# A change to a kernel

A Trainium2 kernel in Tile. Each change is traced through the code before it is run; then its result is given, and at the end why.

## The inputs

From the reference program:

~~~python
D_MODEL = 1024
BATCH = 1
SEQ = 512
DEPTH = 2
CHUNK = 64
N_META = 16
META_PAD = CHUNK - N_META
D_FF = 2816
LN_EPS = 1e-5
DEEPNORM_ALPHA = (2.0 * DEPTH) ** 0.25
DEEPNORM_BETA = (8.0 * DEPTH) ** -0.25
GDN_HEADS = 4
GDN_DK = 128
GDN_DV = 128
GDN_CONV = 4
RWKV_HEADS = 4
RWKV_HEAD = 64
RWKV_DECAY_RANK = 32
RWKV_A_RANK = 32
RWKV_GATE_RANK = 64
RWKV_LNX_EPS = 64e-5
RET_HEADS = 4
RET_DK = 32
RET_DV = 64
ROPE_BASE = 10000.0
D_A = GDN_HEADS * GDN_DV
D_B = RWKV_HEADS * RWKV_HEAD
D_C = RET_HEADS * RET_DV
D_MIX = D_A + D_B + D_C
GDN_QKV = 2 * GDN_HEADS * GDN_DK + GDN_HEADS * GDN_DV
D_A_IN = GDN_QKV + D_A + 2 * GDN_HEADS
D_B_IN = 3 * D_B + RWKV_DECAY_RANK + RWKV_A_RANK + RWKV_GATE_RANK
D_C_IN = 2 * RET_HEADS * RET_DK + 2 * D_C
D_IN = D_A_IN + D_B_IN + D_C_IN
GDN_SPLITS = (GDN_QKV, GDN_QKV + D_A, GDN_QKV + D_A + GDN_HEADS)
RET_SPLITS = (RET_HEADS * RET_DK, 2 * RET_HEADS * RET_DK, 2 * RET_HEADS * RET_DK + D_C)
~~~

The reference program's inputs, by name, type and shape:

~~~text
x: float32 [1, 512, 1024]
meta_tokens: float32 [16, 1024]
ln_g: float32 [2, 3, 1024]
ln_b: float32 [2, 3, 1024]
w_ff1_in: float32 [2, 1024, 5632]
w_ff1_out: float32 [2, 2816, 1024]
w_ff2_in: float32 [2, 1024, 5632]
w_ff2_out: float32 [2, 2816, 1024]
w_in: float32 [2, 1024, 3720]
w_out: float32 [2, 1024, 1024]
gdn_conv_w: float32 [2, 4, 1536]
gdn_a_log: float32 [2, 4]
gdn_dt_bias: float32 [2, 4]
gdn_norm_w: float32 [2, 128]
rwkv_mu: float32 [2, 896]
rwkv_w0: float32 [2, 256]
rwkv_w_up: float32 [2, 32, 256]
rwkv_a0: float32 [2, 256]
rwkv_a_up: float32 [2, 32, 256]
rwkv_g_up: float32 [2, 64, 256]
rwkv_k_k: float32 [2, 256]
rwkv_k_a: float32 [2, 256]
rwkv_r_k: float32 [2, 4, 64]
rwkv_lnx_g: float32 [2, 256]
rwkv_lnx_b: float32 [2, 256]
ret_norm_g: float32 [2, 256]
ret_norm_b: float32 [2, 256]
~~~

## The kernel

This version passes the check below. Parts that the changes do not touch are left out, as marked.

~~~python
import math
from contextlib import ExitStack
import numpy as np
import concourse.bass as bass
import concourse.tile as tile
from concourse import mybir
from concourse._compat import with_exitstack
F32 = mybir.dt.float32
F32R = mybir.dt.float32r
I32 = mybir.dt.int32
AF = mybir.ActivationFunctionType
ALU = mybir.AluOpType
PSUM = bass.MemoryType.PSUM
DRAM = bass.MemoryType.DRAM
L = 2
T = 528
NMAX = 272
NH = (272, 256)
T0 = (0, 272)
NF = 22
GROUPS = ((0, 8), (8, 8), (16, 6))
ALPHA = (2.0 * L) ** 0.25
LN_EPS = 1e-5
SUPERS = (
# ... lines 25 to 27 left out
LEVELS = (1, 2, 4, 8, 16, 32)
DECAY = -0.5 * math.exp(-0.5)
_C = {}
# ... lines 31 to 36 left out
_P = {}
_n = 0
for _name, _w in (("lng", 24), ("lnb", 24), ("conv", 48), ("mu", 7), ("a0", 2), ("kk", 2), ("ka", 2), ("rk", 2),
                  ("lxg", 2), ("lxb", 2), ("rg", 2), ("rb", 2), ("nw", 1), ("dt", 4), ("al", 4)):
    _P[_name] = (_n, _n + _w)
    _n += _w
NPAR = _n
def bc(ap, axis, shape):
    return ap.unsqueeze(axis).to_broadcast(list(shape))
@with_exitstack
def body(ctx, tc, xT, w1i, w1o, w2i, w2o, win, wba, wout, par, wsm, wupx, cst, tab, out):
    nc = tc.nc
# ... lines 49 to 55 stand in the diff
    wk = ctx.enter_context(tc.tile_pool(name="work", bufs=1))
# ... lines 57 to 64 stand in the diff
        return wk.tile([128, *shape], dt, tag="W1", name=name, bufs=NW1)
    def WS(*shape, dt=F32, name="ws"):
# ... lines 67 to 72 stand in the diff
    nc.sync.dma_start(out=C, in_=cst)
    cs = {k: C[:, a:b] for k, (a, b) in _C.items()}
    lvl = cs["lvl"].rearrange("p (l i) -> p l i", l=6)
    lvl0 = cs["lvl0"].rearrange("p (l i) -> p l i", l=4)
    onesm = cp.tile([128, 128], F32, name="onesm")
# ... lines 78 to 80 left out
    def tt(e, o, a, b, op):
        e.tensor_tensor(out=o, in0=a, in1=b, op=op)
    def stt(o, a, s, b, op0, op1):
        V.scalar_tensor_tensor(out=o, in0=a, scalar=s, in1=b, op0=op0, op1=op1)
# ... lines 85 to 89 left out
    def act(o, a, f, **kw):
        A.activation(out=o, in_=a, func=f, **kw)
    def mm(o, l, r, start=True, stop=True):
        PE.matmul(o, lhsT=l, rhs=r, start=start, stop=stop)
# ... lines 94 to 98 left out
        for _ in range(3):
# ... lines 100 to 103 left out
    def split(hi, lo, x, e=V):
        act(hi, x, AF.Copy)
        tt(e, lo, x, hi.bitcast(F32), ALU.subtract)
    def load_w(src, nk):
        raw = wr.tile([128, 1024], F32, tag="raw", name="raw")
        nc.sync.dma_start(out=raw[:, : nk * 128], in_=src)
        w = wh.tile([128, 2, 8, 128], F32R, tag="whl", name="whl")
        r3 = raw.rearrange("p (k c) -> p k c", k=8)
        for a in range(0, nk, 4):
            b = min(nk, a + 4)
            split(w[:, 0, a:b], w[:, 1, a:b], r3[:, a:b])
        return w
    def mm3(ps, w, x, nk, m=128):
        n = ps.shape[-1]
# ... lines 118 to 145 stand in the diff
        for k in range(0, 8, 2):
            tt(V, hv[:, k: k + 2], hv[:, k: k + 2], bc(pm[:, :n], 1, (128, 2, n)), ALU.subtract)
            if k == 0:
                act(sq, hv[:, k: k + 2], AF.Square)
            else:
                s1 = W2(2, n, name="sq")
                act(s1, hv[:, k: k + 2], AF.Square)
                tt(V, sq, sq, s1, ALU.add)
        tt(V, sq[:, 0], sq[:, 0], sq[:, 1], ALU.add)
        chunks = [(s, min(128, n - s)) for s in range(0, n, 128)]
        pv = bank(psB, "pvar")
# ... lines 157 to 165 left out
        rs = rsqrt(v, len(chunks))
        pb = bank(psB, "prs")
        for i, (s, w) in enumerate(chunks):
            d = W1(128, name="diag")
            ts(V, d[:w, :w], cs["id"][:w, :w], rs[:w, i: i + 1], ALU.mult)
            mm(pb[:, s: s + w], ones[:w], d[:w, :w])
        if not last:
            hl = new_hl(hf)
        g0, b0 = _P["lng"][0] + 8 * j, _P["lnb"][0] + 8 * j
        P = S["par"]
        for k in range(0, 8, 2):
            tt(V, hv[:, k: k + 2], hv[:, k: k + 2], bc(pb[:, :n], 1, (128, 2, n)), ALU.mult)
# ... lines 178 to 184 stand in the diff
    def ff_units(l, wi, wo, j, last=False):
        units = []
        def gate(f, fi):
            def run(hf, w):
                n = NH[hf]
                ps = bank(psA, "gate")[:, :n]
                mm3(ps, w, S["hl", hf], 8)
                t = WS(n, name="tanh")
                act(t, ps, AF.Tanh, scale=0.5)
                m = WS(n, name="m")
                stt(m, t, 1.0, ps, ALU.add, ALU.mult)
                S["m", hf] = m
            return (wi[l, 2 * f], 8, run)
        def up(f, fi):
# ... lines 199 to 221 stand in the diff
            for fi in range(gk):
                units.append(gate(k0 + fi, fi))
                units.append(up(k0 + fi, fi))
            for m in range(8):
                units.append(outu(k0, gk, m, k0 + gk == NF))
        units.append((None, 0, lambda hf, w: layer_norm(hf, l, j, last)))
        return units
    def out_units(l):
# ... lines 230 to 241 stand in the diff
    def run_joint(units, lag):
        ws = {}
        for i in range(len(units) + lag):
            if i < len(units):
                src, nk, fn = units[i]
                ws[i] = load_w(src, nk) if src is not None else None
                fn(0, ws[i])
            if i >= lag:
                fn = units[i - lag][2]
                fn(1, ws.pop(i - lag))
    def run_half(units, hf):
        for src, nk, fn in units:
            fn(hf, load_w(src, nk) if src is not None else None)
    def silu2(dst, x, n, src=None):
# ... lines 256 to 275 stand in the diff
                n = NH[hf]
                ps = bank(psA, "ba")[:8, :n]
                mm3(ps, S["wba"], S["hl", hf], 8, m=8)
                t = WS(n, name="baT")
                act(t[:8], ps, AF.Copy)
                gdn_gates(hf, t)
            return (None, 0, run)
        def conv(i):
            def run(hf, w):
                n = NH[hf]
                ps = bank(psA, "qkv")[:, :n]
                mm3(ps, w, S["hl", hf], 8)
                p = WS(n + 3, name="pc")
                act(p[:, 3:], ps, AF.Copy)
                if hf == 0:
                    G.memset(p[:, 0:3], 0.0)
                    hq = wk.tile([128, 3], F32, tag="halo", name="halo", bufs=4)
                    G.tensor_copy(hq, p[:, n: n + 3])
                    halo[i] = hq
                else:
                    G.tensor_copy(p[:, 0:3], halo.pop(i))
                c = WS(n, name="conv")
                c0 = _P["conv"][0] + 4 * i
# ... lines 299 to 314 stand in the diff
                n = NH[hf]
                ps = bank(psA, "rw")[:, :n]
                mm3(ps, w, S["hl", hf], 8)
                p = WS(n + 1, name="pr")
                act(p[:, 1:], ps, AF.Copy)
                if hf == 0:
                    G.memset(p[:, 0:1], 0.0)
                    hq = wk.tile([128, 3], F32, tag="halo", name="halo", bufs=4)
                    G.tensor_copy(hq[:, 0:1], p[:, n: n + 1])
# ... lines 324 to 361 stand in the diff
                n = NH[hf]
                ps = bank(psA, "z")[:, :n]
# ... lines 364 to 372 stand in the diff
        units += [rw(i) for i in range(7)]
# ... lines 374 to 423 stand in the diff
    def gdn_gates(hf, baT):
        P = S["par"]
        sup = SUPERS[hf]
        ns = len(sup)
        N4 = ns * 4
# ... lines 429 to 431 left out
        pt = bank(psB, "pba")
        for i, (s, n, _, _, _) in enumerate(sup):
# ... lines 434 to 440 left out
        V.reciprocal(out=beta, in_=beta)
# ... lines 442 to 445 left out
        act(e, e, AF.Exp, scale=-1.0)
        ts(V, s_, e, 2.0, ALU.add)
        V.reciprocal(out=s_, in_=s_)
# ... lines 449 to 457 left out
        tt(V, v4(g), v4(ax), bc(S["nega"], 1, (128, ns, 4)), ALU.mult)
        pg = bank(psB, "pg")
        mm(pg[:, :N4], cs["u2"], g)
        Gt = wk.tile([128, 32], F32, tag="G", name="G", bufs=2)
        V.tensor_copy(Gt[:, :N4], pg[:, :N4])
        V.tensor_copy(Gt[:, 16: 16 + N4], g)
        S["beta", hf] = v4(beta)
        S["G", hf] = v4(Gt[:, :N4])
# ... lines 466 to 473 stand in the diff
            return ap.rearrange("p (h i) -> p h i", h=4)
        gU = W2(4, n, name="gU")
        tt(G, gU[:n], bc(cs["u2"][:n, :n], 1, (n, 4, n)), bc(g, 2, (n, 4, n)), ALU.mult)
        pG = bank(psB, "pG")[:, : 4 * n].rearrange("p (h i) -> p h i", h=4)
        mm(pG, ones[:n], gU[:n])
        eG = W2(4, n, name="eG")
        act(eG, pG, AF.Exp)
        dec = W1(4, Cn, name="dec")
# ... lines 482 to 489 left out
        keT = qeT = None
        qeT = W2(4, n, name="qeT")
        tt(G, qeT, qk[:, :, 1, s: s + n], eG, ALU.mult)
        if S.get("Sg") is not None:
            keT = W2(4, n, name="keT")
            tt(G, keT, qk[:, :, 0, s: s + n], eG, ALU.mult)
        gl = wk.tile([128, 2, 4], F32, tag="gl", name="gl", bufs=2)
        for c in range(nch):
            G.tensor_copy(gl[:, c], eG[:, :, c * Cn + Cn - 1])
        nk, nq = TI(4, "nk"), TI(4, "nq")
# ... lines 500 to 508 left out
        ts(V, nk[:n], nk[:n], 4e-6, ALU.add)
        ts(V, nq[:n], nq[:n], 4e-6, ALU.add, 1e-5 * 128, ALU.mult)
        rk = rsqrt(nk[:n], 4, n)
        sk, D = TI(4, "sk"), TI(4, "D")
        stt(sk[:n], nk[:n], 0.5, rk, ALU.mult, ALU.mult)
        tt(V, D[:n], rk, rk, ALU.mult)
        tt(V, D[:n], D[:n], beta, ALU.mult)
        kd = W2(4, 128, name="kd")
# ... lines 517 to 523 stand in the diff
        for h in range(4):
            for c in range(nch):
                cc = slice(s + c * Cn, s + c * Cn + Cn)
                mm(pA[ro(c): ro(c) + Cn, h], qk[:, h, 0, cc], qk[:, h, :, cc])
        dD, M, qd = W1(4, Cn, name="dD"), W1(4, Cn, name="M"), W1(4, Cn, name="qd")
# ... lines 529 to 536 stand in the diff
        vh = W2(4, 128, name="vh")
        for c in range(nch):
            r = slice(64 * c, 64 * c + Cn)
            cc = slice(c * Cn, c * Cn + Cn)
            Sg = S.get("Sg")
            R = d["vs"]
            if Sg is not None:
                pks = bank(psB, "pks").rearrange("p (h d) -> p h d", h=4)
                for h in range(4):
                    mm(pks[r, h], d["keT"][:, h, cc], Sg[:, h])
                tt(V, R[r], R[r], pks[r], ALU.subtract)
                Sd = W2(4, 128, name="Sd")
                tt(G, Sd, Sg, bc(d["gl"][:, c], 2, (128, 4, 128)), ALU.mult)
            pvh = bank(psB, "pvh").rearrange("p (h d) -> p h d", h=4)
            for h in range(4):
                mm(pvh[r, h], d["X"][r, h], R[r, h])
            tt(V, vh[r], pvh[r], bc(d["D"][r], 2, (Cn, 4, 128)), ALU.mult)
            pS = bank(psB, "pS").rearrange("p (h d) -> p h d", h=4)
            for h in range(4):
                mm(pS[:, h], d["kd"][r, h], vh[r, h])
            for h in range(4):
                if Sg is not None:
                    mm(po[r, h], d["qeT"][:, h, cc], Sg[:, h], True, False)
                mm(po[r, h], d["qd"][r, h], vh[r, h], Sg is None, True)
            S2 = st.tile([128, 4, 128], F32, tag="Sg", name="Sg")
            if Sg is not None:
                tt(V, S2, Sd, pS, ALU.add)
            else:
                act(S2, pS, AF.Copy)
            S["Sg"] = S2
        ss = TI(4, "ss")
        jk = W2(512, name="junk")
        for h in range(4):
            act(jk[:n, 128 * h: 128 * h + 128], po[:n, h], AF.Square, accum_out=ss[:n, h: h + 1])
        stt(ss[:n], ss[:n], 1.0 / 128, d["nq"][:n], ALU.mult, ALU.add)
        rs = rsqrt(ss[:n], 4, n)
        on = W2(4, 128, name="on")
        tt(V, on[:n], po[:n], bc(rs, 2, (n, 4, 128)), ALU.mult)
        return on
    def gdn_post(hf, si, on):
        s, n, _, _, _ = SUPERS[hf][si]
        pt = bank(psB, "pot")[:, : 4 * n].rearrange("p (h t) -> p h t", h=4)
# ... lines 579 to 587 stand in the diff
        for h in range(4):
            V.bn_stats(out=s6[:n, h], in_=py[:n, h])
        me, df, va = TI(4, "me"), TI(4, "df"), TI(4, "va")
        tt(V, me[:n], s6[:n, :, 1], s6[:n, :, 4], ALU.add)
        ts(V, me[:n], me[:n], 0.5, ALU.mult)
        tt(V, df[:n], s6[:n, :, 1], s6[:n, :, 4], ALU.subtract)
        tt(V, va[:n], s6[:n, :, 2], s6[:n, :, 5], ALU.add)
        stt(df[:n], df[:n], 0.25, df[:n], ALU.mult, ALU.mult)
        stt(va[:n], va[:n], 1.0 / 64, df[:n], ALU.mult, ALU.add)
        ts(V, va[:n], va[:n], eps, ALU.add)
        rs = rsqrt(va[:n], 4, n)
        yn = W1(4, 64, name="yn")
        tt(V, yn[:n], py[:n], bc(me[:n], 2, (n, 4, 64)), ALU.subtract)
        tt(V, yn[:n], yn[:n], bc(rs, 2, (n, 4, 64)), ALU.mult)
        return yn
# ... lines 603 to 609 stand in the diff
        def pc(ap):
            return ap.rearrange("p j (c t) -> p j c t", c=nch)
        def two(name, wide=n):
            return W1(2, wide, name=name)
        xw = WS(n, name="xw")
        act(xw[:32], x1[:32], AF.Tanh)
        G.memset(xw[32:33], 1.0)
        pw = bank(psB, "pw")
# ... lines 618 to 628 left out
        act(iP, pL, AF.Exp, scale=-DECAY)
# ... lines 630 to 640 left out
        pn = bank(psB, "pn")[:, : 2 * n].rearrange("p (j t) -> p j t", j=2)
        mm(pn, cs["b2"], sq)
        rec = sq
        ts(V, rec, pn, 2.0, ALU.mult, 2e-6, ALU.add)
        V.reciprocal(out=rec, in_=rec)
        bb = ta
        stt(bb, ta, 1.0, kap, ALU.add, ALU.mult)
        tt(V, bb, bb, rec, ALU.mult)
# ... lines 649 to 656 stand in the diff
        tt(G, kr[:, :, :, 0], pc(kap), Pt[:, :, :, 0:Cn], ALU.mult)
        tt(G, kr[:, :, :, 1], pc(r_), Pt[:, :, :, 1:], ALU.mult)
        pcm = wk.tile([128, 2, 2, 2], F32, tag="pcm", name="pcm", bufs=2)
        for c in range(nch):
            tt(G, pcm[:, c], bc(cs["bm"], 1, (128, 2, 2)), Pt[:, :, c, Cn:].to_broadcast([128, 2, 2]), ALU.mult)
        rkp = kap
        tt(G, rkp, r_, kp, ALU.mult)
        pb = bank(psB, "pb")[:, : 2 * n].rearrange("p (j t) -> p j t", j=2)
# ... lines 665 to 671 stand in the diff
        bkc = bk.rearrange("p j (c b) t -> p j c (b t)", c=nch)
        for e in range(2):
            p = bank(psB, "pAr")[:w2, : nch * 4 * Cn].rearrange("p (q i) -> p q i", q=2 * nch)
            er = slice(64 * e, 64 * e + 64)
            for c in range(nch):
                for j in range(2):
                    mm(p[:, 2 * c + j], bkc[er, j, c], kr[er, j, c].rearrange("p a t -> p (a t)"))
# ... lines 679 to 693 stand in the diff
            for j in range(2):
# ... lines 695 to 702 stand in the diff
        Am, UV, kr, bkt, X = d["Am"], d["UV"], d["kr"], d["bkt"], d["X"]
# ... lines 704 to 725 stand in the diff
            for j in range(2):
                if Sb is not None:
                    mm(py[r, 2 * j: 2 * j + 2].rearrange("p h d -> p (h d)"), kr[:, j, c, 1], Sb[:, j], True, False)
                for e in range(2):
                    h = 2 * j + e
                    mm(py[r, h], Am[e][:w2, 2 * c + j, Cn: 2 * Cn], UV[:w2, c, 64 * h: 64 * h + 64],
                       Sb is None, Sb is None or e == 1)
            S2 = st.tile([128, 2, 128], F32, tag="Sr", name="Sr")
            pc4 = bc(d["pcm"][:, c].rearrange("p j e -> p (j e)"), 2, (128, 4, 64))
            S24 = S2.rearrange("p j (e d) -> p (j e) d", e=2)
            if Sb is not None:
                tt(V, S2, Sb, pS, ALU.add)
                tt(V, S24, S24, pc4, ALU.mult)
            else:
                tt(V, S24, pS.rearrange("p j (e d) -> p (j e) d", e=2), pc4, ALU.mult)
            S["Sr"] = S2
        return head_norm(py, n, 64e-5)
    def rwkv_post(hf, si, d, yn):
# ... lines 744 to 750 stand in the diff
        pg = bank(psB, "pgate")[:, : 2 * n].rearrange("p (j t) -> p j t", j=2)
        for j in range(2):
            mm(pg[:, j], S["wsm"][64:128, 128 * j: 128 * j + 128], sg[64:128])
        pt = bank(psB, "pyt")[:, : 2 * n].rearrange("p (j t) -> p j t", j=2)
        y = W1(2, n, name="yr")
        y2 = yn.rearrange("p (j e) d -> p j (e d)", j=2)
        for j in range(2):
            PE.transpose(pt[:, j], y2[:n, j], cs["id"][:n, :n])
            act(y[:, j], pt[:, j], AF.Identity, scale=P2[:, 14 + j: 15 + j], bias=P2[:, 16 + j: 17 + j])
# ... lines 760 to 771 stand in the diff
        mm(pA[:n], k, qb)
        a = W2(4, n, name="at")
        tt(V, a[:n], pA[:n], bc(cs["u"][:n, :n], 1, (n, 4, n)), ALU.mult)
        pv = bank(psB, "pvr")
        for j in range(2):
            PE.transpose(pv[:n, 128 * j: 128 * j + 128], v[:, j], cs["id"])
        PE.transpose(pv[:n, 256:384], k, cs["id"])
        vk = W2(384, name="vk")
        act(vk[:n], pv[:n, :384], AF.Copy)
        Sb = S.get("St")
        py = bank(psB, "pyt2")[:, :256].rearrange("p (h d) -> p h d", h=4)
# ... lines 783 to 796 left out
        yn = head_norm(py, n, LN_EPS)
        P2 = S["par2"]
        pt = bank(psB, "pytt")[:, : 2 * n].rearrange("p (j t) -> p j t", j=2)
        y = W1(2, n, name="yt")
        y2 = yn.rearrange("p (j e) d -> p j (e d)", j=2)
# ... lines 802 to 810 stand in the diff
        P = pp.tile([128, NPAR], F32, name="par")
        nc.sync.dma_start(out=P, in_=par[l])
        S["par"] = P
        S["wsm"] = pp.tile([128, 256], F32, name="wsm")
        nc.sync.dma_start(out=S["wsm"], in_=wsm[l])
        S["wupx"] = pp.tile([33, 256], F32, name="wupx")
        nc.sync.dma_start(out=S["wupx"], in_=wupx[l])
        raw = pp.tile([128, 8, 8], F32, name="wbaraw")
        nc.sync.dma_start(out=raw, in_=wba[l])
        w = pp.tile([128, 2, 8, 8], F32R, name="wba")
        split(w[:, 0], w[:, 1], raw)
        S["wba"] = w
        Q = pp.tile([128, 22], F32, name="par2")
# ... lines 824 to 827 left out
        for at, name in ((7, "nw"), (8, "a0"), (10, "ka"), (14, "lxg"), (16, "lxb"), (18, "rg"), (20, "rb")):
            a, b = _P[name]
            ts(G, Q[:, at: at + b - a], P[:, a:b], 0.5, ALU.mult)
        ts(G, Q[:, 12:14], col("ka"), -0.5, ALU.mult, 1.0, ALU.add)
        S["par2"] = Q
        na = pp.tile([128, 4], F32, name="nega")
        act(na, col("al"), AF.Exp)
        ts(G, na, na, -1.0, ALU.mult)
        S["nega"] = na
        rk2 = pp.tile([128, 2, 128], F32, name="rk2")
# ... lines 838 to 874 stand in the diff
        lo, hi = _C[name]
        c[: a.shape[0], lo:hi] = a
    i = np.arange(128)
    j64 = i % 64
    put("id", np.eye(128))
# ... lines 880 to 884 left out
    for li, s in enumerate(LEVELS):
# ... lines 886 to 889 left out
    for li, s in enumerate(LEVELS[:4]):
# ... lines 891 to 910 left out
def _tables():
# ... lines 912 to 915 left out
    tab = np.zeros((2, 128, 4, NMAX), np.float32)
    for hf in range(2):
        for s, n, _, _, _ in SUPERS[hf]:
# ... lines 919 to 927 left out
def _arrays(inp):
    f = np.float32
    D, FF = 1024, 2816
    a = {}
    h0 = np.concatenate([inp["meta_tokens"], inp["x"][0]], 0).T
# ... lines 933 to 939 left out
    def ffout(w):
        t = w.reshape(L, NF, 128, 8, 128)
        parts = [t[:, k0: k0 + gk].transpose(0, 3, 2, 1, 4).reshape(L, -1) for k0, gk in GROUPS]
# ... lines 943 to 950 left out
    def put(name, v):
        lo, hi = _P[name]
# ... lines 953 to 984 left out
~~~

## The check

Each version is built for the chip and then run in the instruction-level simulator with its race detector on. The run must end, and the outputs must be finite and agree with the reference within bounds. A version can fail by a data race, a semaphore race, a deadlock, NaN or inf, wrong values, a read of memory that it has not written, or a refusal by the build. The simulator fills memory that was never written with NaN and refuses most reads of bytes that still belong to an earlier tile. Tile gives a tile its slot at its first write; tiles of one tag take their slots in the order in which the code first writes them, while other ready work may be reordered; a deadlock over slots is found when the kernel is built.

## Change 1, to the kernel above

~~~diff
--- before.py
+++ after.py
@@ -49,7 +49,7 @@
     V, A, G, PE = nc.vector, nc.scalar, nc.gpsimd, nc.tensor
     cp = ctx.enter_context(tc.tile_pool(name="const", bufs=1))
     pp = ctx.enter_context(tc.tile_pool(name="params", bufs=1))
-    big = ctx.enter_context(tc.tile_pool(name="big", bufs=4))
+    mid = ctx.enter_context(tc.tile_pool(name="mid", bufs=8))
     hlp = ctx.enter_context(tc.tile_pool(name="hl", bufs=1))
     wr = ctx.enter_context(tc.tile_pool(name="wraw", bufs=3))
     wh = ctx.enter_context(tc.tile_pool(name="whl", bufs=3))
@@ -57,8 +57,8 @@
     st = ctx.enter_context(tc.tile_pool(name="state", bufs=2))
     psA = ctx.enter_context(tc.tile_pool(name="psA", bufs=4, space=PSUM))
     psB = ctx.enter_context(tc.tile_pool(name="psB", bufs=4, space=PSUM))
-    dr = ctx.enter_context(tc.tile_pool(name="dram", bufs=2, space=DRAM))
-    NW2, NW1, NWS = 11, 10, 6
+    dr = ctx.enter_context(tc.tile_pool(name="dram", bufs=1, space=DRAM))
+    NW2, NW1, NWS = 13, 8, 6
     def W2(*shape, dt=F32, name="w2"):
         return wk.tile([128, *shape], dt, tag="W2", name=name, bufs=NW2)
     def W1(*shape, dt=F32, name="w1"):
@@ -67,6 +67,8 @@
         return wk.tile([128, *shape], dt, tag="WS", name=name, bufs=NWS)
     def TI(n, name="ti"):
         return wk.tile([128, n], F32, tag="TI", name=name, bufs=24)
+    def M8(dt=F32, name="m8"):
+        return mid.tile([128, 8, NMAX], dt, tag="mid", name=name)
     def bank(pool, name="ps"):
         return pool.tile([128, 512], F32, tag="bank", name=name)
     C = cp.tile([128, NCST], F32, name="cst")
@@ -118,28 +120,26 @@
         i = 0
         for k in range(nk):
             for a, b in ((0, 0), (0, 1), (1, 0)):
-                PE.matmul(ps, lhsT=w[:, a, k, :m], rhs=x[:, b, k, :n], start=(i == 0), stop=(i == 3 * nk - 1))
+                PE.matmul(ps, lhsT=w[:, a, k, :m], rhs=x[b][:, k, :n], start=(i == 0), stop=(i == 3 * nk - 1))
                 i += 1
     S = {}
-    def hview():
-        return S["h"].rearrange("p (k t) -> p k t", k=8)
-    def new_h():
-        S["h"] = big.tile([128, 8 * T], F32, tag="big", name="h")
+    def hv_(hf):
+        return S["h", hf][:, :, : NH[hf]]
     def new_hl(hf):
-        S["hl", hf] = hlp.tile([128, 2, 8, NH[hf]], F32R, tag=f"hl{hf}", name=f"hl{hf}")
+        t = hlp.tile([128, 2, 8, NH[hf]], F32R, tag=f"hl{hf}", name=f"hl{hf}")
+        S["hl", hf] = (t[:, 0], t[:, 1])
         return S["hl", hf]
-    def add_r(hf, m, first):
-        hv = hview()[:, m, T0[hf]: T0[hf] + NH[hf]]
+    def add_r(hf, m):
+        hv = hv_(hf)
         if m == 0:
             S["acc", hf] = WS(NH[hf], name="acc")
         elif m == 1:
-            h0 = hview()[:, 0, T0[hf]: T0[hf] + NH[hf]]
-            tt(G, S["acc", hf], h0, hv, ALU.add)
+            tt(G, S["acc", hf], hv[:, 0], hv[:, 1], ALU.add)
         else:
-            tt(G, S["acc", hf], S["acc", hf], hv, ALU.add)
+            tt(G, S["acc", hf], S["acc", hf], hv[:, m], ALU.add)
     def layer_norm(hf, l, j, last=False):
         n, t0 = NH[hf], T0[hf]
-        hv = hview()[:, :, t0: t0 + n]
+        hv = hv_(hf)
         pm = bank(psB, "pmean")
         mm(pm[:, :n], onesm, S["acc", hf])
         sq = W2(2, n, name="sqacc")
@@ -178,7 +178,7 @@
             for i in (k, k + 1):
                 act(hv[:, i], hv[:, i], AF.Identity, scale=P[:, g0 + i: g0 + i + 1], bias=P[:, b0 + i: b0 + i + 1])
             if not last:
-                split(hl[:, 0, k: k + 2], hl[:, 1, k: k + 2], hv[:, k: k + 2])
+                split(hl[0][:, k: k + 2], hl[1][:, k: k + 2], hv[:, k: k + 2])
         if last:
             skip = 16 if hf == 0 else 0
             nc.sync.dma_start(out=out[:, :, t0 + skip - 16: t0 + n - 16], in_=hv[:, :, skip:])
@@ -199,23 +199,23 @@
             def run(hf, w):
                 n = NH[hf]
                 if fi == 0:
-                    S["g", hf] = big.tile([128, 2, 8, NMAX], F32R, tag="big", name="g")
+                    S["g", hf] = (M8(F32R, "ghi"), M8(F32R, "glo"))
                 g = S["g", hf]
                 ps = bank(psA, "up")[:, :n]
                 mm3(ps, w, S["hl", hf], 8)
                 m = S["m", hf]
                 tt(V, m, m, ps, ALU.mult)
-                split(g[:, 0, fi, :n], g[:, 1, fi, :n], m)
+                split(g[0][:, fi, :n], g[1][:, fi, :n], m)
             return (wi[l, 2 * f + 1], 8, run)
         def outu(k0, gk, m, lastg):
             def run(hf, w):
-                n, t0 = NH[hf], T0[hf]
+                n = NH[hf]
                 ps = bank(psA, "ffo")[:, :n]
                 mm3(ps, w, S["g", hf], gk)
-                hv = hview()[:, m, t0: t0 + n]
+                hv = hv_(hf)[:, m]
                 stt(hv, ps, 0.25 / ALPHA, hv, ALU.mult, ALU.add)
                 if lastg:
-                    add_r(hf, m, True)
+                    add_r(hf, m)
             o = (k0 * 8 + m * gk) * 128 * 128
             return (wo[l, o: o + gk * 128 * 128].rearrange("(p c) -> p c", p=128), gk, run)
         for k0, gk in GROUPS:
@@ -230,12 +230,12 @@
         units = []
         for m in range(8):
             def run(hf, w, m=m):
-                n, t0 = NH[hf], T0[hf]
+                n = NH[hf]
                 ps = bank(psA, "out")[:, :n]
                 mm3(ps, w, S["hl", hf], 8)
-                hv = hview()[:, m, t0: t0 + n]
+                hv = hv_(hf)[:, m]
                 stt(hv, ps, 1.0 / ALPHA, hv, ALU.mult, ALU.add)
-                add_r(hf, m, True)
+                add_r(hf, m)
             units.append((wout[l, m], 8, run))
         units.append((None, 0, lambda hf, w: layer_norm(hf, l, 1)))
         return units
@@ -256,20 +256,13 @@
         t = WS(n, name="tanh")
         act(t, x, AF.Tanh, scale=0.5)
         stt(dst, t, 1.0, x, ALU.add, ALU.mult)
-    def in_units(l, after):
+    def in_units(l):
         P = S["par"]
         units = []
-        QZ, RS = {}, {}
-        def qz(hf):
-            if hf not in QZ:
-                QZ[hf] = big.tile([128, 16, NMAX], F32, tag="big", name="qkvz")
-                S["qz", hf] = QZ[hf]
-            return QZ[hf]
-        def rs(hf):
-            if hf not in RS:
-                RS[hf] = big.tile([128, 16, NMAX], F32, tag="big", name="rest")
-                S["rs", hf] = RS[hf]
-            return RS[hf]
+        def keep(hf, name):
+            if (name, hf) not in S:
+                S[name, hf] = M8(name=name)
+            return S[name, hf]
         halo = {}
         def ba():
             def run(hf, w):
@@ -299,16 +292,13 @@
                 act(c, ps, AF.Identity, scale=P[:, c0 + 3: c0 + 4])
                 for tap in (0, 1, 2):
                     stt(c, p[:, tap: tap + n], P[:, c0 + tap: c0 + tap + 1], c, ALU.mult, ALU.add)
-                t = qz(hf)
                 if i < 4:
-                    d = t[:, 2 * i + 1, :n]
+                    d = keep(hf, "qk")[:, 2 * i + 1, :n]
                 elif i < 8:
-                    d = t[:, 2 * (i - 4), :n]
+                    d = keep(hf, "qk")[:, 2 * (i - 4), :n]
                 else:
-                    d = t[:, i, :n]
+                    d = keep(hf, "vz")[:, i - 8, :n]
                 silu2(d, c, n)
-                if i == 11:
-                    after(hf, "gdn")
             return (win[l, i], 8, run)
         def rw(i):
             def run(hf, w):
@@ -324,38 +314,40 @@
                     halo[12 + i] = hq
                 else:
                     G.tensor_copy(p[:, 0:1], halo.pop(12 + i)[:, 0:1])
-                d = rs(hf)[:, i, :n]
-                m0 = _P["mu"][0] + i
-                act(d, ps, AF.Identity, scale=S["par2"][:, i: i + 1])
-                stt(d, p[:, 0:n], P[:, m0: m0 + 1], d, ALU.mult, ALU.add)
-                if i == 6:
-                    after(hf, "rwkv")
+                d = keep(hf, "rk")[:, i, :n]
+                mu = P[:, _P["mu"][0] + i: _P["mu"][0] + i + 1]
+                if i in (4, 5):
+                    c = WS(n, name="vmix")
+                    act(c, ps, AF.Identity, scale=S["par2"][:, i: i + 1])
+                    for s, _, nch, Cn, _ in SUPERS[hf]:
+                        for q in range(nch):
+                            a, b = s + q * Cn, s + (nch - 1 - q) * Cn
+                            stt(d[:, b: b + Cn], p[:, a: a + Cn], mu, c[:, a: a + Cn], ALU.mult, ALU.add)
+                else:
+                    act(d, ps, AF.Identity, scale=S["par2"][:, i: i + 1])
+                    stt(d, p[:, 0:n], mu, d, ALU.mult, ALU.add)
             return (win[l, 12 + i], 8, run)
         def rt(i):
             def run(hf, w):
                 n = NH[hf]
                 ps = bank(psA, "rt")[:, :n]
                 mm3(ps, w, S["hl", hf], 8)
-                d = rs(hf)[:, 7 + i, :n]
+                d = keep(hf, "rt")[:, i, :n]
                 if i < 2:
                     q = WS(n, name="rq")
                     act(q, ps, AF.Copy)
                     pr = bank(psB, "rot")[:, :n]
                     mm(pr, cs["rot"], q)
-                    if i == 0:
-                        tb = wk.tile([128, 4, NMAX], F32, tag="tab", name="tab", bufs=1)
-                        nc.sync.dma_start(out=tb[:, :, :n], in_=tab[hf, :, :, :n])
-                        S["tab"] = tb
-                    tb = S["tab"]
-                    tt(V, d, pr, tb[:, 2 * i + 1, :n], ALU.mult)
-                    tt(G, q, q, tb[:, 2 * i, :n], ALU.mult)
+                    tb = [W2(n, name="tab") for _ in range(2)]
+                    for j in range(2):
+                        nc.sync.dma_start(out=tb[j], in_=tab[hf, :, 2 * i + j, :n])
+                    tt(V, d, pr, tb[1], ALU.mult)
+                    tt(G, q, q, tb[0], ALU.mult)
                     tt(G, d, d, q, ALU.add)
                 elif i < 4:
                     act(d, ps, AF.Copy)
                 else:
                     silu2(d, ps, n)
-                if i == 5:
-                    after(hf, "ret")
             return (win[l, 19 + i], 8, run)
         def zz(i):
             def run(hf, w):
@@ -364,9 +356,7 @@
                 mm3(ps, w, S["hl", hf], 8)
                 z = WS(n, name="zt")
                 silu2(z, ps, n)
-                act(qz(hf)[:, 12 + i, :n], z, AF.Copy, scale=S["par2"][:, 7:8])
-                if i == 3:
-                    after(hf, "z")
+                act(keep(hf, "vz")[:, 4 + i, :n], z, AF.Copy, scale=S["par2"][:, 7:8])
             return (win[l, 25 + i], 8, run)
         units.append(ba())
         units += [conv(i) for i in (4, 5, 6, 7, 0, 1, 2, 3, 8, 9, 10, 11)]
@@ -374,50 +364,73 @@
         units += [rt(i) for i in range(6)]
         units += [zz(i) for i in range(4)]
         return units
-    def inverse(M, nch, Cn, ro, heads=4):
-        lo, n = ro(0), Cn
-        if nch == 2:
-            lo, n = 0, 128
-        n = slice(lo, lo + n)
-        nn = n.stop - n.start
-        idc = bc(cs["idc"][n, :Cn] if nch == 2 else cs["id"][n, n], 1, (nn, heads, Cn))
-        X = Y = None
-        for li, s in enumerate(LEVELS):
-            if s >= Cn:
-                break
-            mask = bc((lvl if nch == 2 else lvl0)[n, li, :Cn], 1, (nn, heads, Cn))
-            lastl = 2 * s >= Cn
-            pz = bank(psB, "pz")[:, : heads * Cn].rearrange("p (h i) -> p h i", h=heads)
-            for h in range(heads):
-                for c in range(nch):
-                    r = slice(ro(c), ro(c) + Cn)
-                    if s == 1:
-                        mm(pz[r, h], M(c, h), cs["id"][r, r])
-                    else:
-                        mm(pz[r, h], M(c, h), Y[r, h])
-            Zt = W1(heads, Cn, name="zt")
-            tt(V, Zt[n], pz[n], mask, ALU.mult)
-            X2 = W1(heads, Cn, name="x")
-            px = bank(psB, "px")[:, : heads * Cn].rearrange("p (h i) -> p h i", h=heads)
-            for h in range(heads):
-                for c in range(nch):
-                    r = slice(ro(c), ro(c) + Cn)
-                    if s == 1:
-                        mm(px[r, h], Zt[r, h], cs["id"][r, r])
-                    else:
-                        mm(px[r, h], Zt[r, h], X[r, h])
-            tt(V, X2[n], idc if s == 1 else X[n], px[n], ALU.subtract)
-            if not lastl:
-                Y2 = W1(heads, Cn, name="y")
-                if s == 1:
-                    tt(V, Y2[n], idc, Zt[n], ALU.subtract)
-                else:
-                    py = bank(psB, "py")[:, : heads * Cn].rearrange("p (h i) -> p h i", h=heads)
-                    for h in range(heads):
-                        for c in range(nch):
-                            r = slice(ro(c), ro(c) + Cn)
-                            mm(py[r, h], X[r, h], Zt[r, h])
-                    tt(V, Y2[n], Y[n], py[n], ALU.subtract)
+    def inverse(si, dg, dw, nch, Cn):
+        BS = 16
+        nb = Cn // BS
+        n = nch * Cn
+        HS = Cn * Cn + Cn * 16 // nb if nb > 1 else Cn * Cn
+        blk = Cn * BS + BS if nb > 1 else Cn * Cn
+        parts = nch * 8 * nb
+        Mg, Am = dg["M"], dw["Am"]
+        def M(c, h):
+            r = slice(64 * c, 64 * c + Cn)
+            return Mg[r, h] if h < 4 else Am[h % 2][r, 2 * c + (h - 4) // 2, :Cn]
+        def at(t, off, ap):
+            return bass.AP(tensor=t.tensor, offset=t.offset + off, ap=ap)
+        key = "md" if nch == 2 else "md0"
+        S["ix"] = 1 - S.get("ix", 0)
+        md, xd = S[key, S["ix"]], S["xd", S["ix"]]
+        for c in range(nch):
+            r = slice(64 * c, 64 * c + Cn)
+            o = c * 8 * HS
+            nc.sync.dma_start(out=at(md, o, [[Cn, Cn], [HS, 4], [1, Cn]]), in_=Mg[r])
+            for e in range(2):
+                nc.sync.dma_start(out=at(md, o + (4 + e) * HS, [[Cn, Cn], [2 * HS, 2], [1, Cn]]),
+                                  in_=Am[e][r, 2 * c: 2 * c + 2, :Cn])
+        B = W1(BS, BS, name="B")[:parts]
+        nc.sync.dma_start(out=B, in_=at(md, 0, [[blk, parts], [Cn, BS], [1, BS]]))
+        XB = W2(2, BS, BS, name="XB")[:parts]
+        X0 = XB[:, 0]
+        G.memset(X0, 0.0)
+        G.memset(X0.rearrange("p j i -> p (j i)")[:, 0: BS * BS: BS + 1], 1.0)
+        tmp = W1(BS, BS, name="tmp")[:parts]
+        for k in range(BS - 1, 0, -1):
+            sh = (parts, k, BS - k)
+            tt(V, tmp[:, :k, k:], bc(B[:, :k, k], 2, sh), bc(X0[:, k, k:], 1, sh), ALU.mult)
+            tt(V, X0[:, :k, k:], X0[:, :k, k:], tmp[:, :k, k:], ALU.subtract)
+        if nb == 1:
+            X = W1(8, Cn, name="x0")
+            xo = S["xd0", S["ix"]]
+            nc.sync.dma_start(out=xo, in_=X0)
+            nc.sync.dma_start(out=X[:n], in_=at(xo, 0, [[BS, BS], [BS * BS, 8], [1, BS]]))
+            return X
+        V.tensor_copy(XB[:, 1], X0.rearrange("p j i -> p i j"))
+        for x in range(2):
+            nc.sync.dma_start(out=at(xd, x * 16 * HS, [[blk, parts], [Cn, BS], [1, BS]]), in_=XB[:, x])
+        X, Y = W2(8, 64, name="X"), W2(8, 64, name="Y")
+        for x, t in ((1, Y), (0, X)):
+            for c in range(nch):
+                nc.sync.dma_start(out=t[64 * c: 64 * c + 64], in_=at(xd, (x * 16 + c * 8) * HS, [[Cn, Cn], [HS, 8], [1, Cn]]))
+        for li in (4, 5):
+            mask = bc(lvl[:, li], 1, (128, 8, 64))
+            def prod(f, name):
+                p = bank(psB, name).rearrange("p (h i) -> p h i", h=8)
+                for h in range(8):
+                    for c in range(nch):
+                        r = slice(64 * c, 64 * c + 64)
+                        l_, r_ = f(r, c, h)
+                        mm(p[r, h], l_, r_)
+                return p
+            pz = prod(lambda r, c, h: (M(c, h), Y[r, h]), "pz")
+            Zt = W2(8, 64, name="Zt")
+            tt(V, Zt, pz, mask, ALU.mult)
+            px = prod(lambda r, c, h: (Zt[r, h], X[r, h]), "px")
+            X2 = W2(8, 64, name="X")
+            tt(V, X2, X, px, ALU.subtract)
+            if li == 4:
+                py = prod(lambda r, c, h: (X[r, h], Zt[r, h]), "py")
+                Y2 = W2(8, 64, name="Y")
+                tt(V, Y2, Y, py, ALU.subtract)
                 Y = Y2
             X = X2
         return X
@@ -466,8 +479,7 @@
         S["g_", hf] = v4(Gt[:, 16: 16 + N4])
     def gdn_pre(hf, si):
         s, n, nch, Cn, _ = SUPERS[hf][si]
-        t = S["qz", hf]
-        qk = t[:, 0:8].rearrange("p (h j) t -> p h j t", j=2)
+        qk = S["qk", hf].rearrange("p (h j) t -> p h j t", j=2)
         ro = lambda c: 64 * c
         g, Gt, beta = S["g_", hf][:n, si], S["G", hf][:, si], S["beta", hf][:n, si]
         def f4(ap, w):
@@ -517,7 +529,7 @@
         tt(V, kd[:n], pk[:n], bc(kf[:n], 2, (n, 4, 128)), ALU.mult)
         pv = bank(psB, "pv").rearrange("p (h d) -> p h d", h=4)
         for h in range(4):
-            PE.transpose(pv[:n, h], t[:, 8 + h, s: s + n], cs["id"])
+            PE.transpose(pv[:n, h], S["vz", hf][:, h, s: s + n], cs["id"])
         vs = W2(4, 128, name="vs")
         tt(V, vs[:n], pv[:n], bc(sk[:n], 2, (n, 4, 128)), ALU.mult)
         pA = bank(psB, "pA")[:, : 8 * Cn].rearrange("p (h j i) -> p h j i", h=4, j=2)
@@ -529,8 +541,7 @@
         tt(G, dD[:n], dec[:n], bc(D[:n], 2, (n, 4, Cn)), ALU.mult)
         tt(V, qd[:n], pA[:n, :, 1], dec[:n], ALU.mult)
         tt(V, M[:n], pA[:n, :, 0], dD[:n], ALU.mult)
-        X = inverse(lambda c, h: M[ro(c): ro(c) + Cn, h], nch, Cn, ro)
-        return dict(X=X, qd=qd, vs=vs, kd=kd, qeT=qeT, keT=keT, gl=gl, D=D, nq=nq)
+        return dict(M=M, qd=qd, vs=vs, kd=kd, qeT=qeT, keT=keT, gl=gl, D=D, nq=nq)
     def gdn_chain(hf, si, d):
         s, n, nch, Cn, _ = SUPERS[hf][si]
         po = bank(psB, "po").rearrange("p (h d) -> p h d", h=4)
@@ -579,9 +590,9 @@
         for h in range(4):
             PE.transpose(pt[:, h], on[:n, h], cs["id"][:n, :n])
         y = W2(4, n, name="yg")
-        tt(V, y, pt, S["qz", hf][:, 12:16, s: s + n], ALU.mult)
+        tt(V, y, pt, S["vz", hf][:, 4:8, s: s + n], ALU.mult)
         yhl = S["y", hf]
-        split(yhl[:, 0, 0:4, s: s + n], yhl[:, 1, 0:4, s: s + n], y, G)
+        split(yhl[0][:, 0:4, s: s + n], yhl[1][:, 0:4, s: s + n], y, G)
     def head_norm(py, n, eps):
         st6 = TI(24, "st6")
         s6 = st6.rearrange("p (h j) -> p h j", h=4)
@@ -603,7 +614,7 @@
     def rwkv_pre(hf, si):
         s, n, nch, Cn, w = SUPERS[hf][si]
         P, P2 = S["par"], S["par2"]
-        t = S["rs", hf]
+        t = S["rk", hf]
         sl = slice(s, s + n)
         r_, k_, v_ = t[:, 0:2, sl], t[:, 2:4, sl], t[:, 4:6, sl]
         x1 = t[:, 6, sl]
@@ -649,8 +660,8 @@
         bk = W2(2, 2 * nch, w, name="bk")
         if w > Cn:
             G.memset(bk, 0.0)
-        ki = slice(0, 4, 3) if nch == 2 else slice(0, 1)
-        bi = slice(1, 3) if nch == 2 else slice(1, 2)
+        bi = slice(0, 4, 3) if nch == 2 else slice(0, 1)
+        ki = slice(1, 3) if nch == 2 else slice(1, 2)
         tt(G, bk[:, :, bi, :Cn], pc(bb), pc(iP), ALU.mult)
         tt(G, bk[:, :, ki, :Cn], pc(kp), pc(iP), ALU.mult)
         kr = W2(2, nch, 2, Cn, name="kr")
@@ -665,7 +676,9 @@
         for j in range(2):
             mm(pb[:, j], S["rk2"][:, j], rkp[:, j])
         bv = two("bv")
-        tt(V, bv, pb, v_, ALU.mult)
+        for c in range(nch):
+            cc, cv = slice(c * Cn, c * Cn + Cn), slice((nch - 1 - c) * Cn, (nch - c) * Cn)
+            tt(V, bv[:, :, cc], pb[:, :, cc], v_[:, :, cv], ALU.mult)
         Am = []
         w2 = 2 * w
         rmask = cs["rm"] if nch == 2 else cs["rm0"]
@@ -679,15 +692,17 @@
             a = W2(2 * nch, 2 * Cn, name="Am")
             tt(V, a[:w2], p, bc(rmask[:w2, : 2 * Cn], 1, (w2, 2 * nch, 2 * Cn)), ALU.mult)
             Am.append(a)
-        bo = lambda c: w if c == 0 else 0
         UV = W2(nch, 256, name="UV")
         if w > Cn:
             G.memset(UV, 0.0)
         pvt = bank(psB, "pvt")
         for j in range(2):
-            PE.transpose(pvt[:n, 128 * j: 128 * j + 128], v_[:, j], cs["id"])
+            if nch == 2:
+                PE.transpose(pvt[:n, 128 * j: 128 * j + 128], v_[:, j], cs["id"])
+            else:
+                mm(pvt[w: w + Cn, 128 * j: 128 * j + 128], v_[:, j], cs["id"])
         for c in range(nch):
-            r = slice(64 * c, 64 * c + Cn)
+            r = slice(w, w + Cn) if c == 0 else slice(0, Cn)
             act(UV[r, c], pvt[r, :256], AF.Copy)
         pbk = bank(psB, "pbk").rearrange("p (q d) -> p q d", q=4)
         for c in range(nch):
@@ -695,8 +710,7 @@
                 PE.transpose(pbk[:w2, 2 * c + j], bkc[:, j, c], cs["id"])
         bkt = W2(2 * nch, 128, name="bkt")
         act(bkt[:w2], pbk[:w2, : 2 * nch], AF.Copy)
-        X = inverse(lambda c, h: Am[h % 2][bo(c): bo(c) + Cn, 2 * c + h // 2, :Cn], nch, Cn, bo)
-        return dict(Am=Am, UV=UV, bkt=bkt, X=X, kr=kr, pcm=pcm, bv=bv)
+        return dict(Am=Am, UV=UV, bkt=bkt, kr=kr, pcm=pcm, bv=bv)
     def rwkv_chain(hf, si, d):
         s, n, nch, Cn, w = SUPERS[hf][si]
         w2 = 2 * w
@@ -704,22 +718,22 @@
         py = bank(psB, "pyr")[:, :256].rearrange("p (h d) -> p h d", h=4)
         for c in range(nch):
             r = slice(64 * c, 64 * c + Cn)
-            ur = slice(w, w + Cn) if c == 0 else slice(0, Cn)
+            vr = slice(w, w + Cn) if c == 0 else slice(0, Cn)
             Sb = S.get("Sr")
             pR = bank(psB, "pR")[:, :256]
             for j in range(2):
                 if Sb is not None:
-                    mm(pR[ur, 128 * j: 128 * j + 128], kr[:, j, c, 0], Sb[:, j], True, False)
+                    mm(pR[r, 128 * j: 128 * j + 128], kr[:, j, c, 0], Sb[:, j], True, False)
                 for e in range(2):
                     h = 2 * j + e
-                    mm(pR[ur, 64 * h: 64 * h + 64], Am[e][r, 2 * c + j, :Cn], UV[r, c, 64 * h: 64 * h + 64],
+                    mm(pR[r, 64 * h: 64 * h + 64], Am[e][vr, 2 * c + j, :Cn], UV[vr, c, 64 * h: 64 * h + 64],
                        Sb is None, Sb is None or e == 1)
             R = W1(256, name="R")
-            act(R[ur], pR[ur], AF.Copy)
+            act(R[r], pR[r], AF.Copy)
             pu = bank(psB, "pu")[:, :256]
             for h in range(4):
-                mm(pu[ur, 64 * h: 64 * h + 64], X[ur, h], R[ur, 64 * h: 64 * h + 64])
-            act(UV[ur, c], pu[ur], AF.Copy, scale=-1.0)
+                mm(pu[r, 64 * h: 64 * h + 64], X[r, 4 + h], R[r, 64 * h: 64 * h + 64])
+            act(UV[r, c], pu[r], AF.Copy, scale=-1.0)
             pS = bank(psB, "pSr")[:, :256].rearrange("p (j d) -> p j d", j=2)
             for j in range(2):
                 mm(pS[:, j], bkt[:w2, 2 * c + j], UV[:w2, c, 128 * j: 128 * j + 128])
@@ -744,7 +758,7 @@
         s, n, _, _, _ = SUPERS[hf][si]
         P2 = S["par2"]
         sl = slice(s, s + n)
-        x1 = S["rs", hf][:, 6, sl]
+        x1 = S["rk", hf][:, 6, sl]
         sg = WS(n, name="sg")
         act(sg[64:128], x1[64:128], AF.Tanh, scale=0.5)
         ts(V, sg[64:128], sg[64:128], 1.0, ALU.add)
@@ -760,12 +774,12 @@
         tt(G, y, y, d["bv"], ALU.add)
         tt(V, y, y, pg, ALU.mult)
         yhl = S["y", hf]
-        split(yhl[:, 0, 4:6, sl], yhl[:, 1, 4:6, sl], y, G)
+        split(yhl[0][:, 4:6, sl], yhl[1][:, 4:6, sl], y, G)
     def ret_all(hf, si):
         s, n, _, _, _ = SUPERS[hf][si]
-        t = S["rs", hf]
+        t = S["rt", hf]
         sl = slice(s, s + n)
-        q, k, v = t[:, 7, sl], t[:, 8, sl], t[:, 9:11, sl]
+        q, k, v = t[:, 0, sl], t[:, 1, sl], t[:, 2:4, sl]
         qb = W2(4, n, name="qb")
         tt(G, qb, bc(q, 1, (128, 4, n)), bc(cs["hm"], 2, (128, 4, n)), ALU.mult)
         pA = bank(psB, "pAt")[:, : 4 * n].rearrange("p (h t) -> p h t", h=4)
@@ -802,9 +816,9 @@
         for j in range(2):
             PE.transpose(pt[:, j], y2[:n, j], cs["id"][:n, :n])
             act(y[:, j], pt[:, j], AF.Identity, scale=P2[:, 18 + j: 19 + j], bias=P2[:, 20 + j: 21 + j])
-        tt(G, y, y, t[:, 11:13, sl], ALU.mult)
+        tt(G, y, y, t[:, 4:6, sl], ALU.mult)
         yhl = S["y", hf]
-        split(yhl[:, 0, 6:8, sl], yhl[:, 1, 6:8, sl], y, G)
+        split(yhl[0][:, 6:8, sl], yhl[1][:, 6:8, sl], y, G)
     def new_y(hf):
         S["y", hf] = new_hl(hf)
     def load_params(l):
@@ -838,37 +852,63 @@
         for j in range(2):
             ts(V, rk2[:, j], cs["b2"], col("rk", j, 1), ALU.mult, 0.5, ALU.mult)
         S["rk2"] = rk2
-    new_h()
-    nc.sync.dma_start(out=S["h"], in_=xT.rearrange("p k t -> p (k t)"))
-    hv0 = hview()
+    HS64 = 64 * 64 + 64
+    zero = W2(520, name="zero")
+    G.memset(zero, 0.0)
+    for i in range(2):
+        S["md", i] = dr.tile([16, HS64], F32, name=f"md{i}")
+        S["xd", i] = dr.tile([128, 1040], F32, name=f"xd{i}")
+        S["md0", i] = dr.tile([8, 256], F32, name=f"md0{i}")
+        S["xd0", i] = dr.tile([8, 256], F32, name=f"xd0{i}")
+        S["hd", i] = dr.tile([128, 8, NH[i]], F32, name=f"hd{i}")
+        for j in range(2):
+            nc.sync.dma_start(out=S["xd", i][:, 520 * j: 520 * j + 520], in_=zero)
     for hf in range(2):
+        S["h", hf] = M8(name="h")
+        nc.sync.dma_start(out=hv_(hf), in_=xT[:, :, T0[hf]: T0[hf] + NH[hf]])
         hl = new_hl(hf)
         for k in range(0, 8, 2):
-            split(hl[:, 0, k: k + 2], hl[:, 1, k: k + 2], hv0[:, k: k + 2, T0[hf]: T0[hf] + NH[hf]])
+            split(hl[0][:, k: k + 2], hl[1][:, k: k + 2], hv_(hf)[:, k: k + 2])
+    def spill(hf):
+        nc.sync.dma_start(out=S["hd", hf], in_=hv_(hf))
+    def unspill(hf):
+        S["h", hf] = M8(name="h")
+        nc.sync.dma_start(out=hv_(hf), in_=S["hd", hf])
+    def mixer(hf):
+        new_y(hf)
+        for si, (_, _, nch, Cn, _) in enumerate(SUPERS[hf]):
+            dg = gdn_pre(hf, si)
+            dw = rwkv_pre(hf, si)
+            dg["X"] = dw["X"] = inverse(si, dg, dw, nch, Cn)
+            ret_all(hf, si)
+            on = gdn_chain(hf, si, dg)
+            yn = rwkv_chain(hf, si, dw)
+            gdn_post(hf, si, on)
+            rwkv_post(hf, si, dw, yn)
+        for k in ("qk", "vz", "rk", "rt"):
+            S.pop((k, hf))
     for l in range(L):
         load_params(l)
         S["Sg"] = S["Sr"] = S["St"] = None
-        run_joint(ff_units(l, w1i, w1o, 0), 1)
-        hd = dr.tile([128, 8 * T], F32, name="hd")
-        nc.sync.dma_start(out=hd, in_=S["h"])
-        pend = {}
-        def after(hf, what):
-            pend[hf, what] = True
-        run_joint(in_units(l, after), 1)
+        u = ff_units(l, w1i, w1o, 0)
+        run_joint(u[:-9], 1)
         for hf in range(2):
-            new_y(hf)
-            for si in range(len(SUPERS[hf])):
-                d = gdn_pre(hf, si)
-                on = gdn_chain(hf, si, d)
-                gdn_post(hf, si, on)
-                d = rwkv_pre(hf, si)
-                yn = rwkv_chain(hf, si, d)
-                rwkv_post(hf, si, d, yn)
-                ret_all(hf, si)
-        new_h()
-        nc.sync.dma_start(out=S["h"], in_=hd)
-        run_joint(out_units(l), 1)
-        run_joint(ff_units(l, w2i, w2o, 2, last=(l == L - 1)), 1)
+            run_half(u[-9:], hf)
+            spill(hf)
+        u = in_units(l)
+        run_half(u, 0)
+        mixer(0)
+        run_half(u, 1)
+        mixer(1)
+        uo = out_units(l)
+        u = ff_units(l, w2i, w2o, 2, last=(l == L - 1))
+        unspill(0)
+        run_half(uo, 0)
+        run_half(u[:-9], 0)
+        unspill(1)
+        run_half(uo, 1)
+        run_half(u[-9:], 0)
+        run_half(u, 1)
 def _consts():
     c = np.zeros((128, NCST), np.float32)
     def put(name, a):
~~~

### Trace

1. The diff in order, without judgement.
 - Pools: `big` (4 buffers) becomes `mid` (8 buffers of `[128, 8, NMAX]`). The DRAM pool goes to bufs=1. `NW2, NW1` go from 11, 10 to 13, 8.
 - `mm3` takes `x[b][:, k, :n]`; `hl` and `g` become pairs; `h` becomes one tile per half.
 - `in_units`: `keep` makes `qk`, `vz`, `rk`, `rt`. `rw` writes v in swapped chunk order. `rt` loads its tables into W2 tiles.
 - `inverse` is rewritten: GDN and RWKV blocks go to DRAM `md`, diagonal blocks are read back, inverted on VectorE, written to `xd`, reloaded as X and Y, and finished in two levels.
 - `gdn_pre` and `rwkv_pre` return without X; the k and b rows of `bk` swap; `pvt`, `UV`, `pR`, `pu` follow.
 - Main: DRAM tiles `md`, `xd`, `md0`, `xd0`, `hd`; halves run in turn with `spill`, `unspill` and `mixer`.

2. Space. One old `big` slot is 16*272*4 = 17408 bytes, four make 69632. One `mid` slot is 8*272*4 = 8704 bytes, eight make 69632. W2's largest printed tile is `W2(2, n)`, 2*272*4 = 2176 bytes, and two more slots add 4352. The removed `tab` tile was 4*272*4 = 4352 bytes, and two W1 slots go too. There is no growth here.

3. Does `mid` run out? In the first feed-forward, `h` of two halves holds 2 slots, `ghi`/`glo` of two halves hold 4, and the next group's pair for a half adds 2: 8 at most. In the mixer, `qk`, `vz`, `rk`, `rt` of one half hold 4 and those of the next half another 4, while `h` was released after `spill`. Every first write can find a slot once earlier readers finish.

4. Swapped v. For nch=2 and Cn=64, q=0 reads `a = s` and writes `b = s + 64`; q=1 reads s+64 and writes s. After the transpose, `pvt` rows 64-127 hold chunk 0. `UV[r, c]` with c=0 uses `slice(w, w + Cn)`, which is rows 64-127, and c=1 uses rows 0-63. `bv` reads `cv` = (1-c)*64, also swapped. The three agree.

5. Rows of `bk`. `bi = slice(0, 4, 3)` is blocks 0 and 3; `ki` is 1 and 2. Chunk 0 has b in rows 0-63 and k in 64-127; chunk 1 has k in 0-63 and b in 64-127. `M(c, h)` takes `Am` rows 64c, the b rows, while `vr` takes the k rows, matching `UV[vr, c]`. The new `mm(pvt[w: w + Cn, ...], v_[:, j], cs["id"])` gives v transposed in PSUM from SBUF operands, legal for TensorE. The `rm` masks are built in lines left out; `rm` was already shared by chunks with opposite block orders.

6. W2 slots in `inverse`. Held: `vs`, `kd`, `qeT`, `keT`, `kr`, two `Am`, `UV`, `bkt`: 9. `XB` is done once stored. At li=4, `Y`, `X`, `Zt`, `X2` make 13 of 13. `Y2` comes after `py` has read `X` and `Zt`, so those slots are free. The printed part fits; the W1 peak within `rwkv_pre` rests on lines left out.

7. The short super. Cn=16 gives nb=1, HS = 256, blk = 256, parts = 8. `md0` is `[8, 256]`, 2048 elements; head h lies at 256h and partition h reads from 256h. Writer and reader agree. The `xd0` reload uses `[BS * BS, 8]`, again 256 per head.

8. The full super: does the head pitch agree with the block pitch? Cn=64, BS=16, nb=4. `blk = Cn * BS + BS` = 1040, since diagonal block b starts at 16b*64 + 16b = 1040b. For `[[blk, parts], ...]` to step from block 3 of a head to block 0 of the next, a head must span 4*1040 = 4160. The code has `HS = Cn * Cn + Cn * 16 // nb`. The product and floor division come first: 64*16 = 1024, 1024 // 4 = 256, so HS = 4352. The declared row is `HS64 = 64 * 64 + 64` = 4160. The two constants differ by 192.

9. Does anything absorb those 192? Writes: head 0 of chunk 0 fills 0-4095 (`[[Cn, Cn], [HS, 4], [1, Cn]]`), head 1 begins at 4352. Nothing writes 4096-4351, and only `xd` gets the `zero` DMAs; `md` gets none. The load `at(md, 0, [[blk, parts], [Cn, BS], [1, BS]])` has parts = 2*8*4 = 64. Partition 3 starts at 3120 and ends at 3120+15*64+15 = 4095, in range. Partition 4 starts at 4160 and reads 4160-4175, then 4224-4239 and 4288-4303, all in the unwritten gap. Partition 5 starts at 5200, while head 1's block 1 lies at 4352+1040 = 5392. So partition 4 reads never-written DRAM, and later ones are off the diagonal.

10. Are the writes within `md`? It holds 16*4160 = 66560 elements, last index 66559. For c=1, o = 8*4352 = 34816. For e=1 the base is 34816 + 5*4352 = 56576. The last element adds 63*64 + 2*4352 + 63 = 12799, giving 69375, which is 2816 elements past the end. Even the e=0 store reaches 52224+12799 = 65023, inside; only e=1 leaves the tile. The `xd` reload for x=1, c=1 has base 24*4352 = 104448 and reaches 104448 + 7*4352 + 4095 = 139007 against 128*1040 = 133120, also outside.

11. Is this path taken on every run? 272 tokens of half 0 exceed the 16 of the short super, and half 1 has 256; `mixer` calls `inverse` for each super, and nch=2 uses `md`. No schedule avoids it, and no semaphore matters to it.

12. The remaining places. Spill and unspill go through `hd` in full per half. Reuse of `md[ix]` by alternation goes through the same tile. Neither precedes the address fault in certainty.

13. Weighing. The head pitch 4352 against the 4160 assumed by the tile size and block pitch gives a store past the end of `md` and a load from elements nothing wrote, on every schedule. NaN or wrong values would only follow from those reads, so the forecast is an out-of-bounds or unwritten access. A builder that bounds a hand-built pattern might refuse it earlier, but the printed lines do not show that.

Verdict before the run: it reads memory that it has not written, or goes out of bounds (chance of passing: 3 in 100).

### Result

The version deadlocked.

~~~text
DeadlockException: Deadlock detected!
Tile par_15110 (needed by I-15111, InstDMACopy from kernel.py::826) is waiting for a slot of tag 'par' (without tag= or offset=, a tile's tag is its name) of pool 'params' (bufs=1); all of that tag's slots are held by par_131.
Tile wsm_15112 (needed by I-15113, InstDMACopy from kernel.py::829) is waiting for a slot of tag 'wsm' (without tag= or offset=, a tile's tag is its name) of pool 'params' (bufs=1); all of that tag's slots are held by wsm_133.
Tile wupx_15114 (needed by I-15115, InstDMACopy from kernel.py::831) is waiting for a slot of tag 'wupx' (without tag= or offset=, a tile's tag is its name) of pool 'params' (bufs=1); all of that tag's slots are held by wupx_135.
Tile wba_15118 (needed by I-15119, InstActivation from kernel.py::93) is waiting for a slot of tag 'wba' (without tag= or offset=, a tile's tag is its name) of pool 'params' (bufs=1); all of that tag's slots are held by wba_139.
Tile halo_4798 (needed by I-4799, InstTensorCopy from kernel.py::286) is waiting for a slot of tag 'halo' (without tag= or offset=, a tile's tag is its name) of pool 'work' (bufs=4); all of that tag's slots are held by halo_4617, halo_4663, halo_4708, halo_4753.
Tile tanh_4986 (needed by I-4987, InstActivation from kernel.py::93) is waiting for a slot of tag 'WS' of pool 'work' (bufs=6); all of that tag's slots are held by conv_4980, pc_4795, pc_4840, pc_4885, pc_4930, pc_4975.
Tile rw_5171 (needed by I-5172, InstMatmult from kernel.py::123) is waiting for a slot of tag 'bank' of pool 'psA' (bufs=4); all of that tag's slots are held by qkv_4996, qkv_5041, qkv_5086, rw_5131.
Tile whl_5283 (needed by I-5284, InstActivation from kernel.py::93) is waiting for a slot of tag 'whl' (without tag= or offset=, a tile's tag is its name) of pool 'whl' (bufs=3); all of that tag's slots are held by whl_5166, whl_5205, whl_5244.
[cut]
~~~

## Trying a fix

The message has `halo_4798` waiting in pool `work` (bufs=4) while four halo tiles hold every slot; the `WS`, `psA`, `whl` and `params` entries queue behind it, and the list is cut. In half 0 each `conv` stores a halo, read only by `halo.pop(i)` in half 1. `run_joint` with lag 1 popped each soon after. `run_half(u, 0)`, which the change puts before `run_half(u, 1)`, keeps all: 12 from `conv` plus 7 from `rw`. One repair is 19 slots at both allocations; joining the halves again would undo the change. Independently, steps 8 to 10 hold: four blocks of 1040 need a head pitch of 4160, but `HS` gives 4352. `Cn * Cn + Cn` gives 4160, matching `HS64`, so that line is mended as well.

~~~diff
--- before.py
+++ after.py
@@ -283,5 +283,5 @@
                 if hf == 0:
                     G.memset(p[:, 0:3], 0.0)
-                    hq = wk.tile([128, 3], F32, tag="halo", name="halo", bufs=4)
+                    hq = wk.tile([128, 3], F32, tag="halo", name="halo", bufs=19)
                     G.tensor_copy(hq, p[:, n: n + 3])
                     halo[i] = hq
@@ -310,5 +310,5 @@
                 if hf == 0:
                     G.memset(p[:, 0:1], 0.0)
-                    hq = wk.tile([128, 3], F32, tag="halo", name="halo", bufs=4)
+                    hq = wk.tile([128, 3], F32, tag="halo", name="halo", bufs=19)
                     G.tensor_copy(hq[:, 0:1], p[:, n: n + 1])
                     halo[12 + i] = hq
@@ -369,5 +369,5 @@
         nb = Cn // BS
         n = nch * Cn
-        HS = Cn * Cn + Cn * 16 // nb if nb > 1 else Cn * Cn
+        HS = Cn * Cn + Cn if nb > 1 else Cn * Cn
         blk = Cn * BS + BS if nb > 1 else Cn * Cn
         parts = nch * 8 * nb
~~~

All 19 halos can now wait for half 1, and layer 1 reuses them after their pops. Fifteen more slots of 12 bytes, padded to 32, add 480 bytes, less than the two removed W1 slots. With pitch 4160, `md` ends at 66560 and `xd` at 133120, exactly their sizes. The risk is a hidden second deadlock: GDN tiles now live through `rwkv_pre`, `inverse` and `ret_all`, whose W1 and W2 peaks partly rest on lines left out. Chance of passing: 77 in 100.

The patched version passed the check.

The check passes, so 19 halo slots and the new pitch suffice together. No run tested the `HS` hunk alone: the first stopped at build, so its fault rests on arithmetic. The patch cures the slot deadlock without adding order and keeps the whole change; it costs 15 more small SBUF slots. Separate tags with 12 slots for `conv` and 7 for `rw` would also do. The patched version was not run on a chip.

## Why change 1 failed

The deciding rule is Tile's slot rule: a tile gets its slot at its first write, as given under the check, and a slot is free again only after the last use of the tile that holds it. Before the change the lag of one unit in `run_joint` protected these lines, with about two halo tiles live.

The pitch has its own rule: where one pattern steps over heads and blocks alike, the head pitch has to equal the number of blocks times the block pitch.

On a chip. The build stops while the instructions are being ordered, so no program exists and nothing reaches a chip.

The trace in hindsight. No step visited the halo tiles. Step 1 listed that the halves run in turn but not what lives between them. Step 3 counted only `mid`, step 6 only W2, and step 12 dismissed "The remaining places" without checking which tiles written in half 0 are read in half 1. The unchanged allocation lines stood beside `halo.pop(i)` in plain view.

The address fault of steps 8 to 10 stands on recount. Step 10 missed that the `xd` store for x=1 also leaves the tile: 69632 + 63*1040 + 975 = 136127 against a last index of 133119. No run showed this fault, since the build of the first version stopped before it and the patched version no longer has it. Step 13 ranked it first although a slot deadlock is found earlier, at build.

To carry over. When a change makes one half run to its end before the other starts, count every tile written in the first half and read in the second, unchanged lines included, against the `bufs` of its tag.
